# A change to a kernel

A Trainium2 kernel in raw Bass. Each change is traced through the code before it is run; then its result is given, and at the end why.

## The inputs

From the reference program:

~~~python
D_MODEL = 1024
BATCH = 1
SEQ = 128
DEPTH = 1
DEC_BATCH = 1
DEC_SEQ = 256
PAST_LEN = 128
GRID_W = 64
FOURIER_WIDTH = D_MODEL
N_FOURIER_GROUPS = 8
FOURIER_GROUP_DIM = FOURIER_WIDTH // N_FOURIER_GROUPS
N_RET_HEADS = D_MODEL // 256
RET_HEAD_DIM = 128
RET_WIDTH = N_RET_HEADS * RET_HEAD_DIM
CHUNK = 128
IN_WIDTH = FOURIER_WIDTH + 4 * RET_WIDTH + 2 * D_MODEL
N_EXPERTS = 64
N_EXPERT_GROUPS = 8
TOPK_GROUPS = 4
TOP_K = 8
EXPERT_DIM = 256
SHARED_DIM = 256
ROUTED_SCALE = 2.5
ROPE_BASE = 10000.0
EPS = 1e-6
kernel_name = 'hybrid_fnet_retention_moe_diffusion_step'
_drawn_inputs = setup_inputs
def setup_inputs(seed: int = 0) -> dict:
    key = jax.random.key(seed)
    ks = jax.random.split(key, 32)
    f32 = jnp.float32
    n = lambda i, shape, s: jax.random.normal(ks[i], shape, f32) * s
    gam = 1.0 - 2.0 ** (-5.0 - jnp.arange(N_RET_HEADS, dtype=f32))
    decay0 = jnp.log(gam) - jnp.log1p(-gam)
    st_shape = (DEC_BATCH, DEPTH, N_RET_HEADS, RET_HEAD_DIM, RET_HEAD_DIM)
    return {
        'x_prompt': n(0, (BATCH, SEQ, D_MODEL), 1.0),
        'x_sample': n(1, (DEC_BATCH, DEC_SEQ, D_MODEL), 1.0),
        'state_ret_fwd': n(2, st_shape, 0.5),
        'state_ret_bwd': n(3, st_shape, 0.5),
        'c': n(4, (DEC_BATCH, D_MODEL), 1.0),
        'c_ctx': n(5, (D_MODEL,), 1.0),
        'w_ada': n(6, (DEPTH, D_MODEL, 6 * D_MODEL), 0.5 * D_MODEL ** -0.5),
        'b_ada': n(7, (DEPTH, 6 * D_MODEL), 0.02),
        'norm1_g': 1.0 + n(8, (DEPTH, D_MODEL), 0.01),
        'norm2_g': 1.0 + n(9, (DEPTH, D_MODEL), 0.01),
        'w_in': n(10, (DEPTH, D_MODEL, IN_WIDTH), D_MODEL ** -0.5),
        'ret_decay_fwd': decay0[None] + n(11, (DEPTH, N_RET_HEADS), 0.01),
        'ret_decay_bwd': decay0[None] + n(12, (DEPTH, N_RET_HEADS), 0.01),
        'ret_gn_g': 1.0 + n(13, (DEPTH, RET_WIDTH), 0.01),
        'w_four_out': n(14, (DEPTH, FOURIER_WIDTH, D_MODEL), FOURIER_WIDTH ** -0.5),
        'w_ret_out': n(15, (DEPTH, RET_WIDTH, D_MODEL), RET_WIDTH ** -0.5),
        'w_out': n(16, (DEPTH, D_MODEL, D_MODEL), D_MODEL ** -0.5),
        'w_router': n(17, (DEPTH, D_MODEL, N_EXPERTS), D_MODEL ** -0.5),
        'router_bias': n(18, (DEPTH, N_EXPERTS), 0.01),
        'w_exp_gate': n(19, (DEPTH, N_EXPERTS, D_MODEL, EXPERT_DIM), D_MODEL ** -0.5),
        'w_exp_up': n(20, (DEPTH, N_EXPERTS, D_MODEL, EXPERT_DIM), D_MODEL ** -0.5),
        'w_exp_down': n(21, (DEPTH, N_EXPERTS, EXPERT_DIM, D_MODEL), EXPERT_DIM ** -0.5),
        'w_shared_gate': n(22, (DEPTH, D_MODEL, SHARED_DIM), D_MODEL ** -0.5),
        'w_shared_up': n(23, (DEPTH, D_MODEL, SHARED_DIM), D_MODEL ** -0.5),
        'w_shared_down': n(24, (DEPTH, SHARED_DIM, D_MODEL), SHARED_DIM ** -0.5),
        'final_norm_g': 1.0 + n(25, (D_MODEL,), 0.01),
    }
def setup_inputs(seed=0):
    import zlib
    import numpy as np
    out = dict(_drawn_inputs(seed))
    spreads = {}
    factors = {'state_ret_fwd': 5.785,
     'state_ret_bwd': 4.86,
     'norm1_g': 5.297,
     'norm2_g': 3.075,
     'ret_gn_g': 6.639,
     'final_norm_g': 5.604}
    for name, (base, spread) in spreads.items():
        noise = np.random.default_rng([zlib.crc32(name.encode()), seed]).standard_normal(out[name].shape)
        drawn = base * np.exp(spread * noise) if base else spread * noise
        out[name] = __import__('jax').numpy.asarray(drawn.astype(out[name].dtype))
    for name, factor in factors.items():
        out[name] = (out[name] * factor).astype(out[name].dtype)
    return out
~~~

## The kernel

This version passes the check below. Parts that the changes do not touch are left out, as marked.

~~~python
import numpy as np
import concourse.bass as bass
from concourse import mybir
from concourse.alu_op_type import AluOpType as ALU
from contextlib import ExitStack
F32 = mybir.dt.float32
BF16 = mybir.dt.bfloat16
I32 = mybir.dt.int32
ACT = mybir.ActivationFunctionType
AX = mybir.AxisListType
P = 128
D = 1024
KC = D // P
CTX, LAT = 128, 256
T = CTX + LAT
TT = T // P
H = 4
RW = H * P
G = 8
# ... lines 20 to 39 left out
NOVER = (T - SLOTS) // FSLOTS
KEEP = 4
ROW = D + E
BANKS = 8
def constants():
    a = np.arange
    parts = {}
    parts["ident"] = np.eye(P)
# ... lines 48 to 50 left out
    n = (CTX * P) ** -0.5
# ... lines 52 to 68 left out
    parts["token"] = np.tile(a(T)[None] - T, (P, 1))
# ... lines 70 to 72 left out
    cols = [p + 1, p + 1 + P, LAT - p, LAT - P - p, CTX - 1 - p, p,
            p % SLOTS + 1, p % FSLOTS + 1, p, p % 32 == 0, p % 32 == 1, 0 * p + 1,
            *[np.where(p // FSLOTS % 2 == h, p % FSLOTS + 1, 1e6) for h in range(2)]]
    parts["cols"] = np.stack([np.asarray(c, float) for c in cols], 1)
    at, out, n = {}, [], 0
    for k in ["ident", "cols"] + [k for k in parts if k not in ("ident", "cols")]:
# ... lines 79 to 81 left out
        out.append(v.astype(np.float32))
    return np.concatenate(out, 1), at
def distances():
    delta = np.arange(3 * P)[None] - P - np.arange(P)[:, None]
    return np.concatenate([np.maximum(delta, 0), np.maximum(-delta, 0)], 1).astype(np.float32)
# ... lines 87 to 103 stand in the diff
        if g > 0:
            out.append((f"pos{g - 1}", "A"))
    for n, eng, sums in (("q", "V", "g1"), ("k", "V", "sc2"), ("v", "A", "sh2"), ("sw", "A", None)):
        out.extend((f"{n}{t}", eng) for t in range(TT))
        if sums:
            out.extend((f"{sums}{j}", "V") for j in range(2))
    for t in range(TT):
        out.extend([(f"qT{t}", "A"), (f"kT{t}", "V")])
    out.extend([("state0", "A"), ("state1", "A"), ("sc_ctx", "V")])
    out.extend((f"sc_lat{h}", "V") for h in range(H))
    out.append(("o0", "V"))
    for t in (1, 2):
        out.extend([(f"o{t}", "V"), (f"cross_f{t}", "V"), (f"cross_b{t}", "V")])
    for m in range(KC):
        out.extend([(f"gf{m}", "A"), (f"fo{m}", "V")])
        if m % 4 == 3:
            out.append((f"g2{m // 4}", "V"))
    out.extend((f"retT{t}", "V") for t in range(TT))
    for m in range(KC):
        out.extend([(f"gr{m}", "A"), (f"ro{m}", "V")])
    def turned(t):
        return [(f"h2T{t}0", "A"), (f"h2T{t}1", "V")]
    def back(t):
        return [(f"back{t}0", "A"), (f"back{t}1", "V")]
    out.extend((f"mix{t}{n}", "V") for t in range(2) for n in range(2))
    out.extend(turned(0) + [("mix20", "V")] + turned(1) + back(0) + [("logitsT0", "A"), ("mix21", "V")])
    out.extend(back(1) + [("logitsT1", "A"), ("logits0", "A"), ("logits1", "A")] + turned(2))
    out.extend([("sgu0", "S"), ("logitsT2", "A"), ("sgu1", "S"), ("logits2", "A")] + back(2) + [("sgu2", "S")])
    out.extend([("rank", "V"), ("count", "V"), ("shT0", "A"), ("rankT", "A"), ("shT1", "A"), ("slots0", "V"), ("slots1", "V"),
                ("start", "V"), ("shT2", "A"), ("sd00", "V"), ("sd01", "V"), ("items", "V"), ("shift", "V"), ("sd10", "V"),
                ("rank_f", "V"), ("expert_f", "V"), ("sd11", "V"), ("tokens0a", "A"), ("tokens0b", "A"), ("sd20", "V"), ("sd21", "V")])
    return out
TILES = psum_tiles()
TILE_AT = {name: n for n, (name, _) in enumerate(TILES)}
TURN = {}
for _n, (_name, _eng) in enumerate(TILES):
# ... lines 140 to 146 stand in the diff
    y_prompt, y_sample, new_f, new_b = outs
    ctx = ExitStack()
    with ctx:
        def sb(name, shape, dt=F32):
            return ctx.enter_context(nc.sbuf_tensor(name, shape, dt))
        ring = sb("ring", [P, NSLOT * EXPERT])
        C = sb("consts_sb", [P, NCONST])
        x = sb("x", [P, TT, D])
        hT = sb("hT", [P, KC, T])
        U = sb("U", [P, 3072])
        Fm = sb("Fm", [P, 3072])
        VG = sb("VG", [P, 3072])
        QK = sb("QK", [P, 3072])
# ... lines 160 to 162 left out
        AB = sb("AB", [P, 2, 768])
        work = sb("work", [P, 1024])
        small = sb("small", [P, 320])
# ... lines 166 to 175 left out
        ps = [ctx.enter_context(nc.psum_tensor(f"bank{i}", [P, 512], F32)) for i in range(BANKS)]
        mod_rows = nc.dram_tensor("mod_rows", [4, 2, D], F32, kind="Internal").ap()
        h2_rows = nc.dram_tensor("h2_rows", [T, ROW], F32, kind="Internal").ap()
        sems = {}
        def sem(name):
            if name not in sems:
                sems[name] = ctx.enter_context(nc.semaphore(name))
            return sems[name]
        def const(name, rows=P):
            a, b = CONST_AT[name]
            return C[0:rows, a:b]
        ident = const("ident")
        cols = const("cols")
        uT = U[:, :].rearrange("p (g t) -> p g t", g=G)
        q_nat = U[:, 0:1536].rearrange("p (t n) -> p t n", t=TT)
        k_nat = U[:, 1536:3072].rearrange("p (t n) -> p t n", t=TT)
        sc_sb = U[:, 0:2560].rearrange("p (h n) -> p h n", h=5)
        mergedT = uT
        fmixT = Fm[:, :].rearrange("p (g t) -> p g t", g=G)
        v_nat = VG[:, 0:1536].rearrange("p (t n) -> p t n", t=TT)
        g_nat = VG[:, 1536:3072].rearrange("p (t n) -> p t n", t=TT)
        qT = QK[:, 0:1536].rearrange("p (h t) -> p h t", h=H)
        kT = QK[:, 1536:3072].rearrange("p (h t) -> p h t", h=H)
        retT = qT
        kw = AB[:, :, 0:512]
        lg = small[:, 0:8]
        pw = small[:, 8:32].rearrange("p (c h) -> p c h", c=6)
        ssq = small[:, 32:35]
        rstd = small[:, 35:38]
        dec = small[:, 40:48]
        gn_col = small[:, 48:52]
        s8 = small[:, 56:136].rearrange("p (n c) -> p n c", c=8)
        hst = small[:, 136:184].rearrange("p (n c) -> p n c", c=4)
        AB1 = AB[:, :, :].rearrange("p a b -> p (a b)")
        scale_col = small[:, 184:200].rearrange("p (k c) -> p k c", c=2)
        shift_col = small[:, 200:216].rearrange("p (k c) -> p k c", c=2)
# ... lines 212 to 218 stand in the diff
        scale_in2 = small[:, 280:288]
        shift_in2 = small[:, 288:296]
        diag_2 = work[:, 512:512 + T].rearrange("p (t q) -> p t q", t=TT)
        def rows_of(buf, at):
            return buf[:, at:at + 2048].rearrange("p (c n) -> p c n", c=2)
        DTf = DT[:, :, :].rearrange("p h n -> p (h n)")
        S0f = S0[:, :, :, :].rearrange("p a h e -> p (a h e)")
        wr = DTf[:, 1024:1536].rearrange("p (k e) -> p k e", k=KC)
        dist = MB[:, 0:768]
# ... lines 228 to 234 stand in the diff
            "sc2": (8, AB1[0:2, 0:1024], None),
            "sh2": (6, work[0:2, 0:1024], None),
            "g2": (10, AB1[0:2, 0:1024], QK[0:2, 2048:3072]),
        }
        MOD_AT = {"g1": 0, "sc2": 1, "sh2": 2, "g2": 3}
        g1_rows = rows_of(VG, 0)
        g2_rows = rows_of(U, 0)
        HN = [VG[:, 0:1024], VG[:, 1024:2048], VG[:, 2048:3072]]
        sg_w = Fm[:, 0:2048].rearrange("p (k f) -> p k f", k=KC)
        su_w = QK[:, 1024:3072].rearrange("p (k f) -> p k f", k=KC)
        sd_w = [Fm[:, 2048:3072], QK[:, 0:1024]]
        hTf = hT[:, :, :].rearrange("p k t -> p (k t)")
        y_sum = hTf.rearrange("p (t n d) -> p t n d", t=TT, n=2)
        xg = [VG[:, 1920:1920 + ROW], QK[:, 0:ROW]]
        xT = QK[:, 2048:3072].rearrange("p (k s) -> p k s", k=KC)
# ... lines 250 to 252 left out
        picked = VG[:, 768:768 + T]
        slotT = VG[:, 1152:1152 + KEEP * T // 2].bitcast(BF16).rearrange("p (n t) -> p n t", n=KEEP)
        slotT_next = U[:, 2624:2624 + T].bitcast(BF16).rearrange("p (h t) -> p h t", h=2)
        slotT_half = MB[:, 0:2 * T].bitcast(BF16).rearrange("p (n t) -> p n t", n=DUOS + 1)
        expert_of = S0f[:, E:E * (DUOS + 1)].rearrange("p (n e) -> p n e", n=DUOS)
        expert_next = VG[:, 1920 + ROW:1920 + ROW + E]
        y_hi = Fm[:, 0:512].bitcast(BF16)
        y_mid = Fm[:, 512:1024].bitcast(BF16)
        y_lo = Fm[:, 1024:1536].bitcast(BF16)
        y_rest = Fm[:, 1536:2560]
        s_silu = AB1[:, 0:256]
        s_hid = [AB1[:, 256:512], AB1[:, 512:768], AB1[:, 768:1024]]
        fin_g = AB1[:, 0:1024]
# ... lines 266 to 270 left out
        rankT = U[0:E, 2048:2048 + T]
        rankT_bf = U[0:E, 2048 + T:2048 + T + T // 2].bitcast(BF16)
        rank_f = MB[:, 768:768 + T // 2].bitcast(BF16)
        expert_f = S0f[:, 0:E]
        logitsT = AB1[:, 1024:1024 + T]
        sel_bf = sb("sel_bf", [P, TT, E], BF16)
        bias_row = sb("bias_row", [P, E])
        rg = work[:, :]
# ... lines 279 to 281 left out
        over = rg[0:E, 264:264 + NOVER]
        since, mine, rounds, ahead = [rg[0:E, 280 + n * P:280 + (n + 1) * P] for n in range(4)]
        round_at = rg[0:1, 800:800 + FURTHER]
        tab = DTf[0:1, TT * E:TT * E + 2 * P + 1].bitcast(I32)
# ... lines 286 to 292 stand in the diff
        w_sg = A["w_shared_gate"].rearrange("o (p k) n -> (o p) k n", p=P)
        w_su = A["w_shared_up"].rearrange("o (p k) n -> (o p) k n", p=P)
        w_sd = A["w_shared_down"].rearrange("o (p k) n -> (o p) k n", p=P)
        w_eg = A["w_exp_gate"].rearrange("o e (p k) f -> (o e p) (k f)", p=P)
        w_eu = A["w_exp_up"].rearrange("o e (p k) f -> (o e p) (k f)", p=P)
        w_ed = A["w_exp_down"].rearrange("o e (p j) d -> (o e p) (j d)", p=P)
        b_ada = A["b_ada"]
        def piece(name):
            s = PIECE_AT[name] % NPIECE_SLOTS
            return ring[:, s * PIECE:(s + 1) * PIECE]
        def piece_landed(eng, name):
            n = PIECE_AT[name]
            eng.wait_ge(sem(f"piece_slot{n % NPIECE_SLOTS}"), LANDED[name])
        LANDED, at = {}, [0] * NPIECE_SLOTS
        for n, name in enumerate(PIECES):
# ... lines 308 to 313 left out
        def emptied(eng, name):
            eng.wait_ge(sem(f"emptied_{TILES[TILE_AT[name]][1]}"), TURN[name])
        def computed(eng, name):
            eng.wait_ge(sem("tile_done"), TILE_AT[name] + 1)
        for name in ("tile_done", "emptied_A", "emptied_V", "emptied_S", "emptied_M", "emptied_N"):
# ... lines 319 to 339 left out
        def pieces_done(sp, lo, hi):
            last = len(PIECES)
            slots = range(lo // PIECE, (hi - 1) // PIECE + 1)
            computed(sp, LAST_READ[PIECES[max(n for n in range(last) if n % NPIECE_SLOTS in slots)]])
        @block.sync
        def _(sp):
# ... lines 346 to 349 left out
            sp.dma_start(C[:, 0:NFIRST], consts[:, 0:NFIRST]).then_inc(sem("ident_in"), 16)
            for n, name in enumerate(PIECES):
                if name == "win1":
                    sp.dma_start(C[:, NFIRST:NCONST], consts[:, NFIRST:NCONST]).then_inc(sem("consts_in"), 16)
                dst = piece(name).rearrange("p (k n) -> p k n", k=KC)
                if n >= NPIECE_SLOTS:
                    computed(sp, LAST_READ[PIECES[n - NPIECE_SLOTS]])
# ... lines 357 to 360 left out
                elif name.startswith("win"):
                    i = int(name[3:])
                    sp.dma_start(dst, w_in[:, :, i * 512:(i + 1) * 512]).then_inc(landed, 16)
# ... lines 364 to 369 left out
                else:
                    sp.dma_start(piece(name).rearrange("p (k n) -> p k n", k=H), w_ret).then_inc(landed, 16)
            computed(sp, "fo7")
# ... lines 373 to 383 left out
            computed(sp, "ro7")
# ... lines 385 to 428 left out
        def gather(pool, n, k, landed):
            stand_alone(pool, "pool_passed")
            pool.indirect_dma_start(xg[n], None, h2_rows, bass.IndirectOffsetOnAxis(idx[:, k:k + 1], 0),
                                    bounds_check=T - 1, oob_is_err=False).then_inc(sem(landed), 16)
# ... lines 433 to 445 stand in the diff
            pool.dma_start(S0[:, 0, :, :], A["state_ret_fwd"][0, 0].rearrange("h d e -> d h e")).then_inc(sem("state_in"), 16)
            pool.dma_start(S0[:, 1, :, :], A["state_ret_bwd"][0, 0].rearrange("h d e -> d h e")).then_inc(sem("state_in"), 16)
            pool.dma_start(gn_col, A["ret_gn_g"].rearrange("o (h p) -> (o p) h", p=P), allow_slow_non_contiguous=True).then_inc(sem("gn_in"), 16)
            pool.dma_start(bias_row[:, :], A["router_bias"][0:1, :].broadcast_to([P, E])).then_inc(sem("router_in"), 16)
            def bias_row_of(name, i):
                pool.dma_start(SECTION[name][2], b_ada[0:1, i * D:(i + 1) * D].broadcast_to([2, D])).then_inc(sem(f"{name}_bias_in"), 16)
# ... lines 452 to 457 left out
            def load_rows(name, out):
                pool.wait_ge(sem(f"{name}_stored"), 16)
                src = mod_rows[MOD_AT[name], :, :].rearrange("c n -> (c n)").rearrange("(o n) -> o n", o=1).broadcast_to([P, 2 * D])
# ... lines 461 to 467 left out
            emptied(pool, "state1")
            pool.dma_start(new_f[0, 0].rearrange("h d e -> d h e"), state_sb[:, 0, :, :]).then_inc(sem("states_written"), 16)
            pool.dma_start(new_b[0, 0].rearrange("h d e -> d h e"), state_sb[:, 1, :, :]).then_inc(sem("states_written"), 16)
            computed(pool, "sc_lat3")
            bias_row_of("g2", 5)
            emptied(pool, "sc_lat3")
# ... lines 474 to 476 left out
            computed(pool, "retT2")
            load_rows("g1", g1_rows)
            computed(pool, "mix21")
            load_rows("g2", g2_rows)
            for t in range(TT):
                emptied(pool, f"back{t}0")
                emptied(pool, f"back{t}1")
                pool.dma_start(h2_rows[t * P:(t + 1) * P, 0:D], HN[t]).then_inc(sem("h2_written"), 16)
            pool.wait_ge(sem("w_ready"), 2)
            pool.dma_start(h2_rows[:, D:ROW].rearrange("(t p) e -> p t e", p=P), r_w).then_inc(sem("w_written"), 16)
            pool.wait_ge(sem("h2_written"), 16 * TT)
            pool.wait_ge(sem("w_written"), 16)
            for p in range(2):
                pool.wait_ge(sem("slots_ready"), p + 1)
                if p == 1:
                    computed(pool, "sd21")
                gather(pool, p, p, f"gathered{p}")
            computed(pool, "shT2")
            pool.dma_start(fin_g, A["final_norm_g"].rearrange("(o n) -> o n", o=1).broadcast_to([P, D])).then_inc(sem("fin_in"), 16)
            for p in range(2, LAST + 1):
                pool.wait_ge(sem("slots_ready"), p + 1)
                if p == 2:
                    computed(pool, "tokens0b")
# ... lines 500 to 508 left out
        def _(pe):
            mm = nc.tensor.matmul
            turn = [0]
            def bank(name):
                n = TILE_AT[name]
                assert n == turn[0], (name, TILES[turn[0]])
                turn[0] += 1
                if n >= BANKS:
                    before, eng = TILES[n - BANKS]
                    pe.wait_ge(sem(f"emptied_{eng}"), TURN[before])
                return ps[n % BANKS]
            def done(ins):
                ins.then_inc(sem("tile_done"), 1)
            def row_sums(name, i, parts=(0, 1)):
                for j in parts:
                    w = piece(f"ada{i + j}").rearrange("p (k n) -> p k n", k=KC)
                    o = bank(f"{name}{j}")
                    piece_landed(pe, f"ada{i + j}")
                    for k in range(KC):
# ... lines 528 to 571 stand in the diff
                            ins = mm(o[:, n * 256:(n + 1) * 256], uT[:, g, t * P:(t + 1) * P], const("dft_chan"), start=True, stop=True)
                        done(ins)
                if g > 0:
                    gg = g - 1
                    emptied(pe, f"chan{gg}b")
                    a = AB[:, gg % 2, :].rearrange("p (t n) -> p t n", t=TT)
                    o = bank(f"pos{gg}")
                    cctx = const("dft_ctx")
                    clat = const("dft_lat")
                    for s in range(2):
                        mm(o[:, 0:CTX], a[:, 0, s * P:(s + 1) * P], cctx[:, s * P:(s + 1) * P], start=(s == 0), stop=(s == 1))
                    for n in range(4):
                        tc, s = n // 2, n % 2
                        ins = mm(o[:, CTX:T], a[:, 1 + tc, s * P:(s + 1) * P], clat[:, n * LAT:(n + 1) * LAT], start=(n == 0), stop=(n == 3))
                    done(ins)
            for i, (name, sums) in enumerate((("q", "g1"), ("k", "sc2"), ("v", "sh2"), ("sw", None))):
                w = piece(f"win{2 + i}").rearrange("p (k n) -> p k n", k=KC)
                piece_landed(pe, f"win{2 + i}")
                for t in range(TT):
                    o = bank(f"{name}{t}")
                    for k in range(KC):
                        ins = mm(o[:, :], hT[:, k, t * P:(t + 1) * P], w[:, k, :], start=(k == 0), stop=(k == KC - 1))
                    done(ins)
                if sums:
                    row_sums(sums, SECTION[sums][0])
            for t in range(TT):
                for name, nat in (("q", q_nat), ("k", k_nat)):
                    if t:
                        pe.wait_ge(sem(f"{name}_rotated"), t)
                    else:
                        emptied(pe, f"{name}0")
                    o = bank(f"{name}T{t}")
                    for h in range(H):
                        ins = nc.tensor.transpose(o[:, h * P:(h + 1) * P], nat[:, t, h * P:(h + 1) * P], ident)
                    done(ins)
            emptied(pe, "v2")
            for d in range(2):
                pe.wait_ge(sem("kw_ready"), d + 1)
                o = bank(f"state{d}")
                for h in range(H):
                    ins = mm(o[:, h * P:(h + 1) * P], kw[:, d, h * P:(h + 1) * P], v_nat[:, 0, h * P:(h + 1) * P], start=True, stop=True)
                done(ins)
            emptied(pe, "qT2")
            emptied(pe, "kT2")
            o = bank("sc_ctx")
            for h in range(H):
                ins = mm(o[:, h * P:(h + 1) * P], kT[:, h, 0:P], qT[:, h, 0:P], start=True, stop=True)
            done(ins)
            for h in range(H):
                o = bank(f"sc_lat{h}")
                for j in range(2):
                    ins = mm(o[:, j * LAT:(j + 1) * LAT], kT[:, h, (1 + j) * P:(2 + j) * P], qT[:, h, CTX:T], start=True, stop=True)
                done(ins)
            emptied(pe, "sc_ctx")
            o = bank("o0")
            for h in range(H):
                ins = mm(o[:, h * P:(h + 1) * P], sc_sb[:, 4, h * P:(h + 1) * P], v_nat[:, 0, h * P:(h + 1) * P], start=True, stop=True)
            done(ins)
            pe.wait_ge(sem("state_in"), 32)
            for t in (1, 2):
                o = bank(f"o{t}")
                for h in range(H):
                    emptied(pe, f"sc_lat{h}")
                    for j in range(2):
                        ins = mm(o[:, h * P:(h + 1) * P], sc_sb[:, h, j * LAT + (t - 1) * P:j * LAT + t * P],
                                 v_nat[:, 1 + j, h * P:(h + 1) * P], start=(j == 0), stop=(j == 1))
                done(ins)
                for d, name in ((0, "cross_f"), (1, "cross_b")):
                    o = bank(f"{name}{t}")
                    for h in range(H):
                        ins = mm(o[:, h * P:(h + 1) * P], qT[:, h, t * P:(t + 1) * P], S0[:, d, h, :], start=True, stop=True)
                    done(ins)
            emptied(pe, "pos7")
            for m in range(KC):
                i = m // 4
                if m % 4 == 0:
                    piece_landed(pe, f"win{6 + i}")
                    piece_landed(pe, f"four{i}")
# ... lines 650 to 860 left out
            def slots_of_duo(p):
# ... lines 862 to 868 left out
                spread_rows(ps[7], ident, 2 * j, 2, expert_f).then_inc(sem("slots_done"), 1)
# ... lines 870 to 959 left out
        def _(act):
            chain = [0]
            turns = [0]
            def link(ins):
                chain[0] += 1
                ins.then_inc(sem("act_chain"), 1)
                act.wait_ge(sem("act_chain"), chain[0])
            def tile(name):
                act.wait_ge(sem("tile_done"), TILE_AT[name] + 1)
                return ps[TILE_AT[name] % BANKS]
            def emptied_by(ins, name):
                assert TURN[name] == turns[0] + 1, name
                turns[0] += 1
                ins.then_inc(sem("emptied_A"), 1)
            act.wait_ge(sem("cond_in"), 32)
            for c in range(2):
                nc.scalar.activation(condr[:, :, c::2], cond[:, c, :].unsqueeze(2).broadcast_to([P, KC, 16]), ACT.Silu).then_inc(sem("cond_ready"), 1)
            act.wait_ge(sem("x_in"), 32)
            for t in range(TT):
                if t:
                    act.wait_ge(sem("ssq1"), t)
# ... lines 981 to 995 stand in the diff
                emptied_by(nc.scalar.copy(fmixT[:, g, :], o[:, 0:T]), name)
            act.wait_ge(sem("dec_abs"), 1)
            nc.scalar.activation(s8[:, 1, :], s8[:, 0, :], ACT.Exp, scale=-1.0).then_inc(sem("dec_exp"), 1)
            act.wait_ge(sem("dec_u"), 1)
# ... lines 1000 to 1010 left out
            for t in range(TT):
                o = tile(f"qT{t}")
                emptied_by(nc.scalar.mul(qT[:, :, t * P:(t + 1) * P], o[:, :].rearrange("p (h t) -> p h t", h=H), float(P) ** -0.5), f"qT{t}")
# ... lines 1014 to 1019 left out
            for kind in ("gf", "gr"):
                for m in range(KC):
                    n = m + (KC if kind == "gr" else 0)
                    if n >= 2:
                        emptied(act, f"{'fo' if n - 2 < KC else 'ro'}{(n - 2) % KC}")
                    o = tile(f"{kind}{m}")
                    emptied_by(nc.scalar.activation(tmpg[:, m % 2, :], o[:, 0:T], ACT.Sigmoid), f"{kind}{m}")
            def squares(t):
# ... lines 1028 to 1030 left out
                nc.scalar.activation(rstd[:, t:t + 1], rstd[:, t:t + 1], ACT.Sqrt).then_inc(sem("std2"), 1)
            def turned_2(t):
                o = tile(f"h2T{t}0")
                c = 0 if t == 0 else 1
                for k in range(4):
                    ins = nc.scalar.activation(hT[:, k, t * P:(t + 1) * P], o[:, k * P:(k + 1) * P], ACT.Identity,
                                               bias=shift_2[:, c, k:k + 1], scale=scale_2[:, c, k:k + 1])
# ... lines 1038 to 1047 left out
            def shared_silu(t):
                o = tile(f"sgu{t}")
                if t:
                    emptied(act, f"sgu{t - 1}")
# ... lines 1052 to 1077 left out
            nc.scalar.copy(rankT_bf, o[0:E, 0:T]).then_inc(sem("rankT_ready"), 1)
# ... lines 1079 to 1129 left out
            for t in range(TT):
# ... lines 1131 to 1133 left out
                nc.scalar.activation(rstd[:, t:t + 1], rstd[:, t:t + 1], ACT.Sqrt).then_inc(sem("std3"), 1)
        @block.vector
        def _(dve):
            v = nc.vector
            chain = [0]
            turns = [0]
            def link(ins):
                chain[0] += 1
                ins.then_inc(sem("vec_chain"), 1)
                dve.wait_ge(sem("vec_chain"), chain[0])
            def tile(name):
                dve.wait_ge(sem("tile_done"), TILE_AT[name] + 1)
                return ps[TILE_AT[name] % BANKS]
            def emptied_by(ins, name):
                assert TURN[name] == turns[0] + 1, name
                turns[0] += 1
                ins.then_inc(sem("emptied_V"), 1)
            def row_sum(name, parts=(0, 1)):
                _, row, bias = SECTION[name]
                if bias is not None:
                    dve.wait_ge(sem(f"{name}_bias_in"), 16)
                for j in parts:
                    cut = slice(j * 512, (j + 1) * 512)
                    o = tile(f"{name}{j}")
                    if bias is None:
                        link(v.tensor_copy(row[:, cut], o[0:2, :]))
                    else:
                        link(v.tensor_tensor(row[:, cut], o[0:2, :], bias[:, cut], ALU.add))
                    for q in (32, 64):
                        link(v.tensor_tensor(row[:, cut], o[q:q + 2, :], row[:, cut], ALU.add))
                    emptied_by(v.tensor_tensor(row[:, cut], o[96:98, :], row[:, cut], ALU.add), f"{name}{j}")
                    dve.wait_ge(sem("emptied_V"), turns[0])
                    stand_alone(dve, f"{name}_row")
# ... lines 1167 to 1197 stand in the diff
                    dve.wait_ge(sem("tile_done"), TILE_AT[f"pos{g - 2}"] + 1)
                o = tile(f"chan{g}a")
                emptied_by(v.tensor_copy(a[:, 0:512], o[:, :]), f"chan{g}a")
                o = tile(f"chan{g}b")
# ... lines 1202 to 1211 left out
            link(v.reciprocal(s8[:, 6, :], s8[:, 4, :]))
# ... lines 1213 to 1224 left out
            for c in range(6):
                d = 0 if c in (0, 1, 4) else H
                ins = v.tensor_scalar(pw[:, c, :], lg[:, d:d + H], cols[:, c:c + 1], None, ALU.mult)
# ... lines 1228 to 1230 left out
            v.tensor_copy(cbf[:, 0, :], const("before")).then_inc(sem("cbf_ready"), 1)
            v.memset(cbf[:, 1, :], 1.0).then_inc(sem("cbf_ready"), 1)
            v.tensor_copy(ident_bf[:, :], ident[0:E, 0:E]).then_inc(sem("cbf_ready"), 1)
            for name, nat in (("q", q_nat), ("k", k_nat)):
                for t in range(TT):
# ... lines 1236 to 1241 left out
                    cosb = cos.unsqueeze(1).broadcast_to([P, H, P])
                    sin4 = sin.rearrange("p (a b f) -> p a b f", a=2, b=2)
                    src = o[:, :].rearrange("p (h a b f) -> p h a b f", h=H, a=2, b=2)
                    dst = work[:, 0:512].rearrange("p (h a b f) -> p h a b f", h=H, a=2, b=2)
                    for s in range(2):
                        link(v.tensor_tensor(dst[:, :, :, s, :], src[:, :, :, 1 - s, :],
                                             sin4[:, :, s, :].unsqueeze(1).broadcast_to([P, H, 2, 32]), ALU.mult))
                    ins = v.tensor_tensor(work[:, 512:1024].rearrange("p (h n) -> p h n", h=H), o[:, :].rearrange("p (h n) -> p h n", h=H), cosb, ALU.mult)
                    emptied_by(ins, f"{name}{t}")
                    dve.wait_ge(sem("emptied_V"), turns[0])
                    v.tensor_tensor(nat[:, t, :], work[:, 0:512], work[:, 512:1024], ALU.add).then_inc(sem(f"{name}_rotated"), 1)
# ... lines 1253 to 1256 left out
            by_k = lambda a: a.unsqueeze(1).broadcast_to([P, 2, KC])
# ... lines 1258 to 1266 left out
            for d in range(2):
                v.tensor_tensor(kw[:, d, :].rearrange("p (h n) -> p h n", h=H), k_nat[:, 0, :].rearrange("p (h n) -> p h n", h=H),
                                pw[:, 4 + d, :].unsqueeze(2).broadcast_to([P, H, P]), ALU.mult).then_inc(sem("kw_ready"), 1)
# ... lines 1270 to 1279 left out
            for t in range(TT):
# ... lines 1281 to 1286 left out
                dve.wait_ge(sem("emptied_V"), turns[0])
                if t:
                    for d, name in ((0, "cross_f"), (1, "cross_b")):
# ... lines 1290 to 1292 left out
                        dve.wait_ge(sem("emptied_V"), turns[0])
# ... lines 1294 to 1319 left out
            for m in range(KC):
# ... lines 1321 to 1324 left out
                dve.wait_ge(sem("emptied_V"), turns[0])
                v.tensor_tensor(mergedT[:, m, :], mergedT[:, m, :], work[:, 0:T], ALU.add).then_inc(sem("merged"), 1)
                dve.wait_ge(sem("merged"), m + 1)
            def mixed(t, n):
# ... lines 1329 to 1332 left out
                dve.wait_ge(sem("emptied_V"), turns[0])
# ... lines 1334 to 1339 left out
            def norm_2(t):
                dve.wait_ge(sem("ssq2"), t + 1)
                r = rstd[:, t:t + 1]
                v.tensor_scalar(r, ssq[:, t:t + 1], 1.0 / D, EPS, ALU.mult, ALU.add).then_inc(sem("var2"), 1)
                dve.wait_ge(sem("std2"), t + 1)
                link(v.reciprocal(r, r))
                v.tensor_scalar(diag_2[:, t, :], ident, r, None, ALU.mult).then_inc(sem("diag2_ready"), 1)
# ... lines 1347 to 1433 left out
            def picks(p, k, slotT_k, o_rank, slot_col):
                v.tensor_scalar(slotT_k, o_rank, cols[:, slot_col:slot_col + 1], None, ALU.is_equal).then_inc(sem("slot_found"), 1)
# ... lines 1436 to 1438 left out
                v.tensor_scalar(idx[:, k:k + 1], idx_f[:, k:k + 1], float(T), None, ALU.add).then_inc(sem("slots_ready"), 1)
# ... lines 1440 to 1442 left out
            dve.wait_ge(sem("emptied_V"), turns[0])
# ... lines 1444 to 1447 left out
            dve.wait_ge(sem("emptied_V"), turns[0])
# ... lines 1449 to 1459 left out
            dve.wait_ge(sem("emptied_V"), turns[0])
# ... lines 1461 to 1476 left out
            dve.wait_ge(sem("emptied_V"), turns[0])
# ... lines 1478 to 1484 left out
            dve.wait_ge(sem("emptied_V"), turns[0])
# ... lines 1486 to 1493 left out
            dve.wait_ge(sem("emptied_V"), turns[0])
# ... lines 1495 to 1523 left out
            def pair_weights(p):
                dve.wait_ge(sem(f"gathered{p % 2}"), 16 * (p // 2 + 1))
                for n in range(2):
                    half = slice(n * SLOTS, (n + 1) * SLOTS)
                    v.tensor_copy(cw[half, 0:1], xg[p % 2][half, D + 2 * p + n:D + 2 * p + n + 1]).then_inc(sem("weights_ready"), 1)
                dve.wait_ge(sem("weights_ready"), 2 * (p + 1))
            def picks_of_duo(p, k, halves, onehot):
# ... lines 1531 to 1533 left out
                for h in range(2):
                    v.tensor_scalar(halves[h], ps[6][:, 0:T], cols[:, 12 + h:13 + h], None, ALU.is_equal).then_inc(sem("half_found"), 1)
# ... lines 1536 to 1538 left out
            def weights_of_duo(p, b, onehot):
                v.scalar_tensor_tensor(picked[:, 0:E], xg[b][:, D:ROW], 1.0, onehot, ALU.mult, ALU.mult, accum_out=cw[:, 0:1]).then_inc(sem("weights_ready"), 2)
# ... lines 1541 to 1597 left out
            def residual(t):
                cut = slice(t * D, (t + 1) * D)
                link(v.tensor_tensor(work[:, :], hTf[:, cut], gate[t], ALU.mult))
                v.tensor_tensor(x[:, t, :], x[:, t, :], work[:, :], ALU.add).then_inc(sem("x2_ready"), 1)
                dve.wait_ge(sem("x2_ready"), t + 1)
            def final_norm(t):
                dve.wait_ge(sem("ssq3"), t + 1)
                v.tensor_scalar(rstd[:, t:t + 1], ssq[:, t:t + 1], 1.0 / D, EPS, ALU.mult, ALU.add).then_inc(sem("var3"), 1)
                dve.wait_ge(sem("std3"), t + 1)
                link(v.reciprocal(rstd[:, t:t + 1], rstd[:, t:t + 1]))
                v.scalar_tensor_tensor(x[:, t, :], x[:, t, :], rstd[:, t:t + 1], fin_g, ALU.mult, ALU.mult).then_inc(sem("out_ready"), 1)
# ... lines 1609 to 1637 left out
~~~

## The check

Each version is built for the chip and then run in the instruction-level simulator with its race detector on. The run must end, and the outputs must be finite and agree with the reference within bounds. A version can fail by a data race, a semaphore race, a deadlock, NaN or inf, wrong values, a read of memory that it has not written, or a refusal by the build. The simulator fills memory that was never written with NaN and refuses most reads of bytes that still belong to an earlier tile.

## Change 1, to the kernel above

~~~diff
--- before.py
+++ after.py
@@ -87,17 +87,15 @@
 CONST_AT = constants()[1]
 NCONST = max(b for _, b in CONST_AT.values())
 NFIRST = CONST_AT["cols"][1]
-PIECES = ["ada2", "ada3", "ada0", "ada1", "win0", "win1", "win2", "ada4", "ada5", "win3", "ada8", "ada9", "win4", "ada6", "ada7",
+PIECES = ["ada2", "ada3", "win0", "ada0", "ada1", "win1", "win2", "ada4", "ada5", "win3", "ada8", "ada9", "win4", "ada6", "ada7",
           "win5", "win6", "four0", "ada10", "win7", "four1", "ada11", "win8", "win9", "ret", "out0", "out1"]
 PIECE_AT = {name: n for n, name in enumerate(PIECES)}
 def psum_tiles():
     out = []
     h1 = [(f"h1T{k}", "M" if k % 2 else "N") for k in range(KC)]
-    out.extend([("sc10", "V"), ("sc11", "V"), ("sc1_col", "V")])
-    out.extend(h1[0:4])
-    out.extend([("sh10", "V"), ("sh11", "V"), ("sh1_col", "V")])
-    out.extend(h1[4:8])
-    out.extend((f"uf{g}", "A") for g in range(G))
+    out.extend([("cols1", "V"), ("sc10", "V")] + h1 + [("sc1t0", "V"), ("sc11", "V"), ("sc1t1", "V")])
+    out.extend([("uf0", "A"), ("uf1", "A"), ("sh10", "V"), ("sh11", "V"), ("uf2", "A"), ("sh1t0", "V"), ("sh1t1", "V"), ("uf3", "A"),
+                ("ush", "V"), ("uf4", "A"), ("ushT", "V"), ("uf5", "A"), ("uf6", "A"), ("uf7", "A")])
     for g in range(G + 1):
         if g < G:
             out.extend([(f"chan{g}a", "V"), (f"chan{g}b", "V")])
@@ -140,7 +138,7 @@
     TURN[_name] = sum(e == _eng for _, e in TILES[:_n + 1])
 LAST_READ = {f"ada{i}": f"{name}{i % 2}" for name, i0 in (("sh1", 0), ("sc1", 2), ("g1", 4), ("sh2", 6), ("sc2", 8), ("g2", 10))
              for i in (i0, i0 + 1)}
-LAST_READ |= {"win0": "uf3", "win1": "uf7", "win2": "q2", "win3": "k2", "win4": "v2", "win5": "sw2", "win6": "gf3",
+LAST_READ |= {"win0": "ush", "win1": "uf7", "win2": "q2", "win3": "k2", "win4": "v2", "win5": "sw2", "win6": "gf3",
               "four0": "fo3", "win7": "gf7", "four1": "fo7", "win8": "gr3", "win9": "gr7", "ret": "ro7",
               "out0": "mix20", "out1": "mix21"}
 def trunk_kernel(nc, A, outs, consts, dists):
@@ -212,7 +210,12 @@
         gain_in = small[:, 216:224]
         scale_in = small[:, 224:232]
         shift_in = small[:, 232:240]
-        diag = work[:, 0:T].rearrange("p (t q) -> p t q", t=TT)
+        vectors = AB1[0:3 * KC, 0:P]
+        x_hat = U[:, :].rearrange("p (t d) -> p t d", t=TT)
+        hT_scaled = Fm[:, :].rearrange("p (k t) -> p k t", k=KC)
+        shift_rep = AB1[:, 512:768].rearrange("p (k m) -> p k m", k=KC)
+        uf_shift = small[:, 296:304].rearrange("p (g c) -> p g c", c=2)
+        shift_row = QK[:, 2048:2560]
         scale_2 = small[:, 240:256].rearrange("p (c k) -> p c k", c=2)
         shift_2 = small[:, 256:272].rearrange("p (c k) -> p c k", c=2)
         gain_in2 = small[:, 272:280]
@@ -228,7 +231,7 @@
         tmpg = S0f[:, 0:2 * T].rearrange("p (b t) -> p b t", b=2)
         state_sb = MB[:, :].rearrange("p (d h e) -> p d h e", d=2, h=H)
         shT_sb = MB[:, 0:768].rearrange("p (t j q) -> p t j q", t=TT, j=2)
-        row_1 = {"sc1": QK[:, 0:1024], "sh1": U[:, 0:1024]}
+        row_1 = {"sc1": QK[:, 0:1024], "sh1": QK[:, 1024:2048]}
         junk = {1: VG[:, 2048:3072], 2: VG[:, 2048:3072], 3: QK[:, 0:1024]}
         SECTION = {
             "g1": (4, QK[0:2, 0:1024], QK[0:2, 1024:2048]),
@@ -286,7 +289,7 @@
         tab_expert, tab_valid = tab[0:1, 0:P], tab[0:1, P:2 * P]
         tab_rounds = tab[0:1, 2 * P:2 * P + 1]
         w_ada = A["w_ada"].rearrange("o (p k) n -> (o p) k n", p=P)
-        w_in = A["w_in"].rearrange("o (p k) n -> (o p) k n", p=P)
+        w_in = A["w_in"].rearrange("o (k p) n -> (o p) k n", p=P)
         w_four = A["w_four_out"].rearrange("o (k p) n -> (o p) k n", p=P)
         w_out = A["w_out"].rearrange("o (k p) n -> (o p) k n", p=P)
         w_ret = A["w_ret_out"].rearrange("o (k p) n -> (o p) k n", p=P)
@@ -433,13 +436,14 @@
         @block.gpsimd
         def _(pool):
             columns = lambda a: a.rearrange("o (p k) -> (o p) k", p=P)
-            pool.dma_start(gain_in, columns(A["norm1_g"])).then_inc(sem("columns_in"), 16)
-            pool.dma_start(scale_in, columns(b_ada[0:1, D:2 * D])).then_inc(sem("columns_in"), 16)
-            pool.dma_start(shift_in, columns(b_ada[0:1, 0:D])).then_inc(sem("columns_in"), 16)
+            rows = lambda a: a.rearrange("o (k p) -> (o k) p", p=P)
+            pool.dma_start(vectors[0:KC, :], rows(A["norm1_g"])).then_inc(sem("vectors_in"), 16)
+            pool.dma_start(vectors[KC:2 * KC, :], rows(b_ada[0:1, D:2 * D])).then_inc(sem("vectors_in"), 16)
+            pool.dma_start(vectors[2 * KC:3 * KC, :], rows(b_ada[0:1, 0:D])).then_inc(sem("vectors_in"), 16)
             pool.dma_start(gain_in2, columns(A["norm2_g"])).then_inc(sem("columns2_in"), 16)
             pool.dma_start(scale_in2, columns(b_ada[0:1, 4 * D:5 * D])).then_inc(sem("columns2_in"), 16)
             pool.dma_start(shift_in2, columns(b_ada[0:1, 3 * D:4 * D])).then_inc(sem("columns2_in"), 16)
-            computed(pool, "sh11")
+            computed(pool, "ushT")
             pool.dma_start(dist, dists).then_inc(sem("dist_in"), 16)
             pool.dma_start(dec[:, 0:4], A["ret_decay_fwd"][0:1, :].broadcast_to([P, H])).then_inc(sem("decay_in"), 16)
             pool.dma_start(dec[:, 4:8], A["ret_decay_bwd"][0:1, :].broadcast_to([P, H])).then_inc(sem("decay_in"), 16)
@@ -528,44 +532,69 @@
                         q = k % 4 * 32
                         ins = mm(o[q:q + 32, :], condr[:, k, :], w[:, k, :], start=(k < 4), stop=(k >= KC - 4))
                     done(ins)
-            def column_sums(name):
-                emptied(pe, f"{name}1")
-                o = bank(f"{name}_col")
-                for k in range(KC):
-                    ins = mm(o[:, 2 * k:2 * k + 2], row_1[name][:, k::KC], cols[:, 9:11], start=True, stop=True)
+            def row_turned(name, j):
+                emptied(pe, f"{name}{j}")
+                o = bank(f"{name}t{j}")
+                for k in range(4):
+                    ins = nc.tensor.transpose(o[:, k * P:(k + 1) * P], row_1[name][:, (4 * j + k) * P:(4 * j + k + 1) * P], ident)
                 done(ins)
             def turned_1(k):
                 o = bank(f"h1T{k}")
                 for t in range(TT):
-                    pe.wait_ge(sem("diag_ready"), t + 1)
-                    ins = mm(o[:, t * P:(t + 1) * P], x[:, t, k::KC], diag[:, t, :], start=True, stop=True)
+                    ins = nc.tensor.transpose(o[:, t * P:(t + 1) * P], x_hat[:, t, k * P:(k + 1) * P], ident)
                 done(ins)
+            pe.wait_ge(sem("ident_in"), 16)
+            pe.wait_ge(sem("vectors_in"), 48)
+            done(nc.tensor.transpose(bank("cols1")[:, 0:3 * KC], vectors, ident[0:3 * KC, 0:3 * KC]))
             pe.wait_ge(sem("cond_ready"), 2)
-            row_sums("sc1", 2)
-            pe.wait_ge(sem("ident_in"), 16)
-            column_sums("sc1")
-            for k in range(4):
+            row_sums("sc1", 2, (0,))
+            pe.wait_ge(sem("x_normed_V"), 2)
+            pe.wait_ge(sem("x_normed_A"), 1)
+            for k in range(KC):
                 turned_1(k)
-            row_sums("sh1", 0)
-            column_sums("sh1")
-            for k in range(4, KC):
-                turned_1(k)
-            emptied(pe, "h1T6")
-            emptied(pe, "h1T7")
+            row_turned("sc1", 0)
+            row_sums("sc1", 2, (1,))
+            row_turned("sc1", 1)
             def features(tile, w, m, rhs, kc):
                 o = bank(tile)
                 for k in range(kc):
                     ins = mm(o[:, 0:T], w[:, k, m * P:(m + 1) * P], rhs[:, k, :], start=(k == 0), stop=(k == kc - 1))
                 done(ins)
-            for g in range(G):
-                if g % 4 == 0:
-                    piece_landed(pe, f"win{g // 4}")
-                features(f"uf{g}", piece(f"win{g // 4}").rearrange("p (k n) -> p k n", k=KC), g % 4, hT, KC)
+            win0, win1 = [piece(f"win{i}").rearrange("p (k n) -> p k n", k=KC) for i in range(2)]
+            piece_landed(pe, "win0")
+            pe.wait_ge(sem("scaled_V"), 4)
+            pe.wait_ge(sem("scaled_A"), 4)
+            features("uf0", win0, 0, hT_scaled, KC)
+            features("uf1", win0, 1, hT_scaled, KC)
+            row_sums("sh1", 0)
+            features("uf2", win0, 2, hT_scaled, KC)
+            row_turned("sh1", 0)
+            row_turned("sh1", 1)
+            features("uf3", win0, 3, hT_scaled, KC)
+            pe.wait_ge(sem("shift_ready"), 1)
+            o = bank("ush")
+            for k in range(KC):
+                q = k % 4 * 32
+                ins = mm(o[q:q + 32, :], shift_rep[:, k, :], win0[:, k, :], start=(k < 4), stop=(k >= KC - 4))
+            done(ins)
+            piece_landed(pe, "win1")
+            pe.wait_ge(sem("shifted_V"), 4)
+            pe.wait_ge(sem("shifted_A"), 4)
+            features("uf4", win1, 0, hT, KC)
+            emptied(pe, "ush")
+            o = bank("ushT")
+            for g in range(4):
+                ins = nc.tensor.transpose(o[:, g * P:(g + 1) * P], shift_row[:, g * P:(g + 1) * P], ident)
+            done(ins)
+            for g in range(5, G):
+                features(f"uf{g}", win1, g % 4, hT, KC)
             for g in range(G + 1):
                 if g == 0:
                     pe.wait_ge(sem("consts_in"), 16)
                 if g < G:
                     emptied(pe, f"uf{g}")
+                    if g < 4:
+                        pe.wait_ge(sem("uf_shifted"), g + 1)
                     for tiles, part in (((0, 1), "a"), ((2,), "b")):
                         o = bank(f"chan{g}{part}")
                         for n, t in enumerate(tiles):
@@ -981,15 +1010,29 @@
                 nc.scalar.activation(junk[1], x[:, t, :], ACT.Square, accum_out=ssq[:, t:t + 1]).then_inc(sem("ssq1"), 1)
             act.wait_ge(sem("var1"), 1)
             nc.scalar.activation(rstd, rstd, ACT.Sqrt).then_inc(sem("std1"), 1)
-            emptied(act, "sh1_col")
+            act.wait_ge(sem("rstd1"), 1)
+            nc.scalar.mul(x_hat[:, 2, :], x[:, 2, :], rstd[:, 2:3]).then_inc(sem("x_normed_A"), 1)
+            act.wait_ge(sem("vectors_ready"), 1)
             for k in range(1, KC, 2):
                 o = tile(f"h1T{k}")
-                nc.scalar.activation(hT[:, k, 0:CTX], o[:, 0:CTX], ACT.Identity, bias=shift_col[:, k, 0:1], scale=scale_col[:, k, 0:1])
-                nc.scalar.activation(hT[:, k, CTX:T], o[:, CTX:T], ACT.Identity, bias=shift_col[:, k, 1:2], scale=scale_col[:, k, 1:2]).then_inc(sem("emptied_M"), 1)
-            for g in range(G):
+                nc.scalar.mul(hT_scaled[:, k, :], o[:, 0:T], gain_in[:, k:k + 1]).then_inc(sem("emptied_M"), 1)
+            for k in range(1, KC, 2):
+                act.wait_ge(sem("scale_ready"), k // 4 + 1)
+                act.wait_ge(sem("emptied_M"), k // 2 + 1)
+                nc.scalar.mul(hT_scaled[:, k, 0:CTX], hT_scaled[:, k, 0:CTX], scale_col[:, k, 0:1])
+                nc.scalar.mul(hT_scaled[:, k, CTX:T], hT_scaled[:, k, CTX:T], scale_col[:, k, 1:2]).then_inc(sem("scaled_A"), 1)
+            def features(g):
                 name = f"uf{g}"
                 o = tile(name)
                 emptied_by(nc.scalar.copy(uT[:, g, :], o[:, 0:T]), name)
+            for g in range(3):
+                features(g)
+            act.wait_ge(sem("shift_ready"), 1)
+            for k in range(1, KC, 2):
+                nc.scalar.activation(hT[:, k, 0:CTX], hT_scaled[:, k, 0:CTX], ACT.Identity, bias=shift_col[:, k, 0:1])
+                nc.scalar.activation(hT[:, k, CTX:T], hT_scaled[:, k, CTX:T], ACT.Identity, bias=shift_col[:, k, 1:2]).then_inc(sem("shifted_A"), 1)
+            for g in range(3, G):
+                features(g)
             for g in range(G):
                 name = f"pos{g}"
                 o = tile(name)
@@ -1167,31 +1210,57 @@
             dve.wait_ge(sem("ssq1"), TT)
             v.tensor_scalar(rstd, ssq, 1.0 / D, EPS, ALU.mult, ALU.add).then_inc(sem("var1"), 1)
             dve.wait_ge(sem("std1"), 1)
-            link(v.reciprocal(rstd, rstd))
-            dve.wait_ge(sem("ident_in"), 16)
-            for t in range(TT):
-                v.tensor_scalar(diag[:, t, :], ident, rstd[:, t:t + 1], None, ALU.mult).then_inc(sem("diag_ready"), 1)
-            def row_1_copies(name):
-                for j in range(2):
-                    o = tile(f"{name}{j}")
-                    emptied_by(v.tensor_copy(row_1[name][:, j * 512:(j + 1) * 512], o[:, :]), f"{name}{j}")
-            by_cond = lambda a: a.unsqueeze(2).broadcast_to([P, KC, 2])
-            pair_cols = lambda o: o[:, 0:2 * KC].rearrange("p (k c) -> p k c", c=2)
-            dve.wait_ge(sem("columns_in"), 48)
-            link(v.scalar_tensor_tensor(scale_in, scale_in, 1.0, gain_in, ALU.add, ALU.mult))
-            row_1_copies("sc1")
-            o = tile("sc1_col")
-            emptied_by(v.tensor_tensor(scale_col, pair_cols(o), by_cond(gain_in), ALU.mult), "sc1_col")
+            v.reciprocal(rstd, rstd).then_inc(sem("rstd1"), 1)
+            dve.wait_ge(sem("rstd1"), 1)
+            for t in range(2):
+                v.tensor_scalar(x_hat[:, t, :], x[:, t, :], rstd[:, t:t + 1], None, ALU.mult).then_inc(sem("x_normed_V"), 1)
+            def row_1_copy(name, j):
+                o = tile(f"{name}{j}")
+                emptied_by(v.tensor_copy(row_1[name][:, j * 512:(j + 1) * 512], o[:, :]), f"{name}{j}")
+            def quarters(o, n):
+                return o[:, 0:n * P].rearrange("p (k q r) -> p k r q", k=n, q=4)[:, :, 0:2, :]
+            def columns_of(name, j, out, base):
+                o = tile(f"{name}t{j}")
+                some = slice(4 * j, 4 * j + 4)
+                emptied_by(v.tensor_reduce(out[:, some, :], quarters(o, 4), AX.X, ALU.add), f"{name}t{j}")
+                dve.wait_ge(sem("emptied_V"), turns[0])
+                return v.tensor_tensor(out[:, some, :], out[:, some, :], base[:, some].unsqueeze(2).broadcast_to([P, 4, 2]), ALU.add)
+            o = tile("cols1")
+            emptied_by(v.tensor_copy(small[:, 216:240], o[:, 0:3 * KC]), "cols1")
             dve.wait_ge(sem("emptied_V"), turns[0])
-            link(v.tensor_tensor(scale_col, scale_col, by_cond(scale_in), ALU.add))
-            row_1_copies("sh1")
-            o = tile("sh1_col")
-            emptied_by(v.tensor_tensor(shift_col, pair_cols(o), by_cond(shift_in), ALU.add), "sh1_col")
-            dve.wait_ge(sem("emptied_V"), turns[0])
+            v.tensor_scalar(scale_in, scale_in, 1.0, None, ALU.add).then_inc(sem("vectors_ready"), 1)
+            dve.wait_ge(sem("vectors_ready"), 1)
+            row_1_copy("sc1", 0)
             for k in range(0, KC, 2):
                 o = tile(f"h1T{k}")
-                v.tensor_scalar(hT[:, k, 0:CTX], o[:, 0:CTX], scale_col[:, k, 0:1], shift_col[:, k, 0:1], ALU.mult, ALU.add)
-                v.tensor_scalar(hT[:, k, CTX:T], o[:, CTX:T], scale_col[:, k, 1:2], shift_col[:, k, 1:2], ALU.mult, ALU.add).then_inc(sem("emptied_N"), 1)
+                v.tensor_scalar(hT_scaled[:, k, :], o[:, 0:T], gain_in[:, k:k + 1], None, ALU.mult).then_inc(sem("emptied_N"), 1)
+            def scaled(j):
+                columns_of("sc1", j, scale_col, scale_in).then_inc(sem("scale_ready"), 1)
+                dve.wait_ge(sem("scale_ready"), j + 1)
+                for k in range(4 * j, 4 * j + 4, 2):
+                    dve.wait_ge(sem("emptied_N"), k // 2 + 1)
+                    v.tensor_scalar(hT_scaled[:, k, 0:CTX], hT_scaled[:, k, 0:CTX], scale_col[:, k, 0:1], None, ALU.mult)
+                    v.tensor_scalar(hT_scaled[:, k, CTX:T], hT_scaled[:, k, CTX:T], scale_col[:, k, 1:2], None, ALU.mult).then_inc(sem("scaled_V"), 1)
+            scaled(0)
+            row_1_copy("sc1", 1)
+            scaled(1)
+            row_1_copy("sh1", 0)
+            row_1_copy("sh1", 1)
+            link(columns_of("sh1", 0, shift_col, shift_in))
+            link(columns_of("sh1", 1, shift_col, shift_in))
+            v.tensor_copy(shift_rep.rearrange("p k (r c) -> p k r c", c=2), shift_col.unsqueeze(2).broadcast_to([P, KC, 16, 2])).then_inc(sem("shift_ready"), 1)
+            for k in range(0, KC, 2):
+                v.tensor_scalar(hT[:, k, 0:CTX], hT_scaled[:, k, 0:CTX], shift_col[:, k, 0:1], None, ALU.add)
+                v.tensor_scalar(hT[:, k, CTX:T], hT_scaled[:, k, CTX:T], shift_col[:, k, 1:2], None, ALU.add).then_inc(sem("shifted_V"), 1)
+            o = tile("ush")
+            emptied_by(v.tensor_copy(shift_row, o[:, :]), "ush")
+            o = tile("ushT")
+            emptied_by(v.tensor_reduce(uf_shift, quarters(o, 4), AX.X, ALU.add), "ushT")
+            dve.wait_ge(sem("emptied_V"), turns[0])
+            for g in range(4):
+                emptied(dve, f"uf{g}")
+                v.tensor_scalar(uT[:, g, 0:CTX], uT[:, g, 0:CTX], uf_shift[:, g, 0:1], None, ALU.add)
+                v.tensor_scalar(uT[:, g, CTX:T], uT[:, g, CTX:T], uf_shift[:, g, 1:2], None, ALU.add).then_inc(sem("uf_shifted"), 1)
             for g in range(G):
                 a = AB[:, g % 2, :]
                 if g >= 2:
~~~

### Trace

1. The diff, in order.
- `PIECES`: `win0` moves ahead of `ada0` and `ada1`.
- `psum_tiles`: a new head list with `cols1`, `sc1t*`, `sh1t*`, `ush`, `ushT`. `LAST_READ["win0"]` becomes `ush`.
- New views: `vectors` (AB1[0:24, 0:128]), `x_hat` (U), `hT_scaled` (Fm), `shift_rep` (AB1 512:768), `uf_shift` (small 296:304), `shift_row` (QK 2048:2560). `row_1["sh1"]` moves to QK 1024:2048 and `diag` goes.
- `w_in` is read as `(k p)`.
- Pool loads the vectors as rows, and its later loads wait for `ushT`.
- PE: row transposes, `ush`, and features 0 to 3 taken from `hT_scaled`.
- ACT: scaling and shifting split in two. DVE: the same, plus the addition into `uT`.

2. Tile numbers, by hand: cols1 0, sc10 1, h1T0..7 2..9, sc1t0 10, sc11 11, sc1t1 12, uf0 13, uf1 14, sh10 15, sh11 16, uf2 17, sh1t0 18, sh1t1 19, uf3 20, ush 21, uf4 22, ushT 23, uf5..7 24..26. PE calls `bank` in exactly that order, so its assertion holds. DVE empties cols1, sc10, sc1t0, sc11, sc1t1, sh10, sh11, sh1t0, sh1t1, ush, ushT, which matches its V turns 1 to 11. ACT empties uf0 to uf7 in order. h1T uses N for even k and M for odd k, each counting 1 to 4.

3. Can the bank waits form a cycle? Tile n waits for n−8. h1T6 waits for cols1 and h1T7 for sc10, both emptied by DVE before its h1T loop. sc1t0 waits for h1T0, sc11 for h1T1, uf0 for h1T3, sh11 for h1T6, uf2 for h1T7. These are released by the gain pass, which needs only `vectors_ready`, not the scale. ush waits for uf0, uf4 for uf1, ushT for sh10, uf5 for sh11, uf7 for sh1t0. All of these are emptied before the later producer is needed.

4. Can the cross waits hang? ACT handles uf0 to uf2, then waits `shift_ready`. DVE raises that after sh1t1, tile 19, which needs nothing from ACT after uf2. PE computes uf3 and then waits `shift_ready`; uf3's bank needs sc1t1, which is emptied. DVE shifts, then takes `ush`, which PE issues after `shift_ready`. uf4 waits for `shifted_V` 4 and `shifted_A` 4, neither of which needs uf3 emptied. DVE's `emptied(dve, "uf3")` is met because ACT takes uf3 after its shift. No cycle appears.

5. Ring pieces: PE needs ada2, ada3, win0, ada0, ada1, win1, which is the load order. With the slot count left out, take 3, 4 or 5 slots: the evicted pieces are ada2, ada3 or win0, finished at sc10, sc11 and ush, none of which needs the evicting piece. `ush` is the last reader of win0, since uf3 is tile 20 and ush is 21. `sh1` parts 0 and 1 still end at `sh10` and `sh11`.

6. Is the vector path legal and written? Three DMAs fill partitions 0:8, 8:16 and 16:24 of `vectors`; PE waits 48 on `vectors_in` and `ident_in` 16, then transposes 24×128 with a 24×24 identity into `[:, 0:24]`. DVE copies this to small 216:240, which is `gain_in`, `scale_in`, `shift_in` in load order. Then `scale_in` gets 1.0 and `vectors_ready` rises.

7. `x_hat`: DVE writes t=0 and 1, ACT t=2, after `rstd1`. DVE has no `x_in` wait, but it waited `ssq1` for 3, raised by ACT after `x_in` 32. PE waits 2 and 1 before h1T0. `uT` overlays `x_hat`: ACT writes uT[0] only after tile uf0, issued after every h1T transpose, and the Trainium skill's TensorE page says matmuls complete in program order. Closed.

8. Feature order: block k of `x_hat` holds features 128k+p, matching `w_in` as `(k p)`, the row-loaded vectors and `row_1` slices (4j+k)·128. The condition matmuls keep `w_ada` at `(p k)` with `condr`, as before. Every later use of `w_in` goes with this `hT`, so q, k, v and gates agree. The second norm uses its own `scale_2` and `shift_2` columns.

9. `quarters`: column index is q·32+r; keeping r 0:2 and summing q over 4 gives both conditions for each of four blocks. All 128 rows of sc1 and sh1 are written, four quadrants of 32, so no transpose reads NaN. Scale is x̂·gain·(1+b+ada), the old product regrouped. `shift_rep` has 32 columns alternating c, so `ush` partitions q·32+r carry partial sums for c=r%2, and `uf_shift[g, c]` sums the four. Thus uf0..3 get Wᵀshift added once; uf4..7 use the shifted `hT`. No double count.

10. In-place scaling: DVE at k=0, 2, 4, 6 waits `emptied_N` 1, 2, 3, 4; ACT at k=1, 3, 5, 7 waits `emptied_M` 1 to 4 and `scale_ready` 1, 1, 2, 2. `scale_col` halves complete before their signals.

11. Does the shift read `hT_scaled` before its own engine's scaling lands? The skill's VectorE page says DRAIN does not protect a same-engine read. DVE has no direct wait on `scaled_V`, but it waited for tile sh10, which PE issues after `scaled_V` 4 and `scaled_A` 4. ACT waited for tile uf0, behind the same two waits. The first half of each pair carries no increment; the skill's PSUM page calls the ScalarE and VectorE queues strict FIFO, so the second half's signal covers it. Closed. `shift_col` is linked twice before the copy and the shifts.

12. Reuse: `fmixT` overwrites `hT_scaled` only after pos0, behind uf4's wait on both shifted semaphores. QK bias loads follow Pool's `ushT` wait, after sh1t1 read `row_1["sh1"]`. `uf_shifted` is waited by chan0 to 3 at g+1, after DVE's `emptied` wait on ACT's copy. The placement of `cond`, `condr` and other early views is left out; `condr` must survive to g2, so it is not in U or Fm.

13. DVE lost its `ident_in` wait; its tile cols1 stands behind PE's own wait. Operands: `scalar.mul` takes a per-partition column, which ScalarE scale allows; the reduction's output is fp32 in SBUF with one PSUM input.

14. No fault was found in the printed lines. The riskiest access is the shift's read of `hT_scaled` without a local wait, closed by the tile waits on sh10 and uf0 behind `pe.wait_ge(sem("scaled_V"), 4)` and its ACT twin. The remaining doubt is in left-out buffer views. The forecast is a pass.

Verdict before the run: it passes the check (chance of passing: 81 in 100).

### Result

The version passed the check. It also gave the right result on a Trainium2 chip.

## Why change 1 passed

A near version failed with a data race:

~~~text
RaceCondition: Single-core race (core 0)
WRITE(QK) without proper synchronization with prior op READ(QK) which is PE instruction #90, but this WRITE is only synchronized with PE instructions through #81. The current op is SDMA packets on SWDGE queue 0 (qPoolDynamic) engines 0,1 (#13 on engine 0).
Prior Instruction I-1487 :  PE Matmult wait:S[emptied_V]>=3 out=[dt.float32@bank2_set:[[512, 128], [1, 128]]] in=[dt.float32@consts_sb_set:[[2968, 128], [1, 128]], dt.float32@QK_set+1024:[[3072, 128], [1, 128]]] start_tensor_calc=True stop_tensor_calc=True is_transpose=True tile_size=(128, 128) tile_position=(0, 0) 
[cut]
~~~

From that version to this one:

~~~diff
--- before.py
+++ after.py
@@ -444,5 +444,5 @@
             pool.dma_start(scale_in2, columns(b_ada[0:1, 4 * D:5 * D])).then_inc(sem("columns2_in"), 16)
             pool.dma_start(shift_in2, columns(b_ada[0:1, 3 * D:4 * D])).then_inc(sem("columns2_in"), 16)
-            computed(pool, "sh11")
+            computed(pool, "ushT")
             pool.dma_start(dist, dists).then_inc(sem("dist_in"), 16)
             pool.dma_start(dec[:, 0:4], A["ret_decay_fwd"][0:1, :].broadcast_to([P, H])).then_inc(sem("decay_in"), 16)
~~~

The place where the near version broke is the reuse of QK. The change moves `row_1["sh1"]` into `QK[:, 1024:2048]`, and SECTION keeps the `g1` bias rows in `QK[0:2, 1024:2048]`. PE now reads `row_1["sh1"]` in the transposes `sh1t0` and `sh1t1`, tiles 18 and 19. `computed(pool, "ushT")` waits for `tile_done` 24, so it holds Pool until both have read.

The near version kept `computed(pool, "sh11")`, tile 16, which needs only `tile_done` 17. The message fits this. The prior read is a transpose at `QK_set+1024` into bank 2 with `S[emptied_V]>=3`. Tile 18 lies in bank 2 and follows tile 10, `sc1t0`, whose V turn is 3. So it is the first transpose of `sh1t0`. The write is a SWDGE DMA, likely the `g1` bias load; its call is left out and the message does not name it.

In the kernel before, `row_1["sh1"]` lay in `U[:, 0:1024]` and `row_1["sc1"]` in `QK[:, 0:1024]`, clear of that bias, so the `sh11` wait sufficed. The rule, that a DMA may overwrite bytes that another engine reads only behind a wait covering their last reader, comes from the code and the message.

The trace in hindsight. The deciding step is 12: "QK bias loads follow Pool's `ushT` wait, after sh1t1 read `row_1["sh1"]`". Recounted, `ushT` is tile 23, behind `sh1t0` at 18 and `sh1t1` at 19. Step 14 ranked another access as the riskiest, while the near version broke at the one step 12 closed.

Step 5 tried slot counts of 3, 4 and 5 because the real one is left out. Step 12 also rested on unseen lines: the bias load's call and the place of `condr`. The pass settles these doubts for the simulator, and the chip's right result was seen on that run.

To carry over. When a change moves a buffer into bytes that a later DMA overwrites and its last reader becomes a later instruction, check that the DMA's wait names a tile at or after that reader.
